# A change to a kernel

A Trainium2 kernel in Tile. Each change is traced through the code before it is run; then its result is given, and at the end why.

## The inputs

From the reference program:

~~~python
D_MODEL = 1024
BATCH = 1
SEQ = 256
DEPTH = 1
GRID_W = 64
CTX_LEN = 256
HGRN_HEADS = 4
HGRN_DK = 128
HGRN_DV = 128
HGRN_W = HGRN_HEADS * HGRN_DK
GLA_HEADS = 4
GLA_DK = 64
GLA_DV = 128
GLA_WK = GLA_HEADS * GLA_DK
GLA_WV = GLA_HEADS * GLA_DV
GLA_GATE_RANK = 16
GLA_GATE_NORMALIZER = 16.0
CHUNK = 64
IN_SIZES = (HGRN_W, HGRN_W, HGRN_W, HGRN_W, HGRN_W,
            GLA_WK, GLA_WK, GLA_WV, GLA_GATE_RANK, GLA_GATE_RANK, GLA_WV,
            D_MODEL, D_MODEL)
IN_DIM = sum(IN_SIZES)
N_EXPERTS = 32
TOP_K = 4
D_EXPERT = 1024
SWIGLU_LIMIT = 7.0
SWIGLU_ALPHA = 1.702
MOE_BLOCK = 256
NORM_EPS = 1e-6
kernel_name = "hybrid_hgrn2_gla_moe_prefix_dit"
_drawn_inputs = setup_inputs
def setup_inputs(seed: int = 0) -> dict:
    key = jax.random.key(seed)
    ks = jax.random.split(key, 27)
    nrm = lambda k, shape, s: jax.random.normal(k, shape, jnp.float32) * s
    gain = lambda k, shape: 1.0 + 0.02 * jax.random.normal(k, shape, jnp.float32)
    D, E, F = D_MODEL, N_EXPERTS, D_EXPERT
    return {
        "x": nrm(ks[0], (BATCH, SEQ, D), 1.0),
        "c": nrm(ks[1], (BATCH, D), 1.0),
        "ctx": nrm(ks[2], (BATCH, CTX_LEN, D), 1.0),
        "c_ctx": nrm(ks[3], (D,), 1.0),
        "w_ada": nrm(ks[4], (DEPTH, D, 6 * D), 0.5 * D ** -0.5),
        "b_ada": nrm(ks[5], (DEPTH, 6 * D), 0.01),
        "g_pre_mix": gain(ks[6], (DEPTH, D)),
        "g_post_mix": gain(ks[7], (DEPTH, D)),
        "g_pre_ffn": gain(ks[8], (DEPTH, D)),
        "g_post_ffn": gain(ks[9], (DEPTH, D)),
        "w_in": nrm(ks[10], (DEPTH, D, IN_DIM), D ** -0.5),
        "hgrn_lb": nrm(ks[11], (DEPTH + 1, 2, HGRN_W), 0.1),
        "hgrn_norm_w": gain(ks[12], (DEPTH, HGRN_DV)),
        "gla_gk_w2": nrm(ks[13], (DEPTH, 2, GLA_GATE_RANK, GLA_WK), GLA_GATE_RANK ** -0.5),
        "gla_gk_b": nrm(ks[14], (DEPTH, 2, GLA_WK), 0.1),
        "gla_norm_w": gain(ks[15], (DEPTH, GLA_DV)),
        "w_up_a": nrm(ks[16], (DEPTH, HGRN_W, D), HGRN_W ** -0.5),
        "w_up_b": nrm(ks[17], (DEPTH, GLA_WV, D), GLA_WV ** -0.5),
        "w_o": nrm(ks[18], (DEPTH, D, D), D ** -0.5),
        "w_router": nrm(ks[19], (DEPTH, D, E), D ** -0.5),
        "b_router": nrm(ks[20], (DEPTH, E), 0.01),
        "w_gate": nrm(ks[21], (DEPTH, E, D, F), D ** -0.5),
        "b_gate": nrm(ks[22], (DEPTH, E, F), 0.01),
        "w_up": nrm(ks[23], (DEPTH, E, D, F), D ** -0.5),
        "b_up": nrm(ks[24], (DEPTH, E, F), 0.01),
        "w_down": nrm(ks[25], (DEPTH, E, F, D), F ** -0.5),
        "b_down": nrm(ks[26], (DEPTH, E, D), 0.01),
    }
def setup_inputs(seed=0):
    import zlib
    import numpy as np
    out = dict(_drawn_inputs(seed))
    spreads = {}
    factors = {'g_post_mix': 4.354,
     'g_post_ffn': 8.0,
     'hgrn_norm_w': 7.767,
     'gla_norm_w': 4.674,
     'b_router': 2.9,
     'b_gate': 8.0,
     'b_up': 8.0,
     'b_down': 8.0}
    for name, (base, spread) in spreads.items():
        noise = np.random.default_rng([zlib.crc32(name.encode()), seed]).standard_normal(out[name].shape)
        drawn = base * np.exp(spread * noise) if base else spread * noise
        out[name] = __import__('jax').numpy.asarray(drawn.astype(out[name].dtype))
    for name, factor in factors.items():
        out[name] = (out[name] * factor).astype(out[name].dtype)
    return out
~~~

## The kernel

This version passes the check below. Parts that the changes do not touch are left out, as marked.

~~~python
from contextlib import ExitStack
import concourse.bass as bass
import concourse.tile as tile
from concourse import mybir
from concourse.masks import make_identity
from concourse._compat import with_exitstack
F32 = mybir.dt.float32
F32R = mybir.dt.float32r
I32 = mybir.dt.int32
BF16 = mybir.dt.bfloat16
U32 = mybir.dt.uint32
AF = mybir.ActivationFunctionType
ALU = mybir.AluOpType
AX = mybir.AxisListType
ENG = mybir.EngineType
PSUM = bass.MemoryType.PSUM
P = 128
D = 1024
KT = D // P
L = 256
T = 512
NB = T // P
EPS = 1e-6
NE = 32
SLOTS = 64
BASE = 32
UNIT = 2048
URGENT = 2000
RING_A = 4
RING_B = 8
RING_C = 4
RING_X = 2
RING_D = 3
REST = 12
WARM = 21
# ... lines 36 to 38 left out
CLOCK_N = 2
CLOCK_E = 29
BLOCKS = (0, 2, 1, 3)
C_ZB, C_IA, C_OGA, C_QB, C_VB, C_R, C_OGB, C_MGA, C_MGB = (
    1024, 1536, 2048, 2560, 3072, 3584, 3616, 4128, 5152)
@with_exitstack
def kernel_body(
# ... lines 46 to 50 left out
    out,
    dbg=None,
):
    nc = tc.nc
    dbg = dbg or (lambda name, ap: None)
    def bcast_row(ap, n):
        return bass.AP(tensor=ap.tensor, offset=ap.offset, ap=[[0, P], [1, n]])
    def mm(o, a, b, start, stop):
        nc.tensor.matmul(o, lhsT=a, rhs=b, start=start, stop=stop, skip_group_check=True)
    def mm3(o, a, b, start, stop):
        mm(o, a[0], b[0], start, False)
        mm(o, a[0], b[1], False, False)
        mm(o, a[1], b[0], False, stop)
    def tr(o, i, n=P):
        nc.tensor.transpose(o, i, ident[:n, :n])
    const = ctx.enter_context(tc.tile_pool(name="const", bufs=1, side="left"))
    rings = [ctx.enter_context(tc.tile_pool(name="ring_a", bufs=RING_A, side="left"))]
    slots = [0] * RING_A
    scan_ctx = ExitStack()
    scan = scan_ctx.enter_context(tc.tile_pool(name="scan", bufs=1, side="left"))
    mix_ctx, mid_ctx = ExitStack(), ExitStack()
    mix = mix_ctx.enter_context(tc.tile_pool(name="mix", bufs=1, side="right"))
    mid = mid_ctx.enter_context(tc.tile_pool(name="mid", bufs=1, side="right"))
    ps_ctx = ExitStack()
    pb = ps_ctx.enter_context(tc.tile_pool(name="pb", bufs=3, space=PSUM))
    px = ps_ctx.enter_context(tc.tile_pool(name="px", bufs=2, space=PSUM))
    psc = ps_ctx.enter_context(tc.tile_pool(name="psc", bufs=1, space=PSUM))
    po = ps_ctx.enter_context(tc.tile_pool(name="po", bufs=2, space=PSUM))
    stream = []
    loaded = {}
    at = {"load": 0, "take": 0, "done": 0, "turn": 0, "bank": 0, "until": 0}
    def cols(key, w, c0, n=256):
        stream.append((key, w[:, c0:c0 + n].rearrange("(kt p) n -> p kt n", p=P)))
    def rows_(key, w, k0, n):
        stream.append((key, w[k0 * P:(k0 + n) * P, :].rearrange("(kt p) n -> p kt n", p=P)))
    def load_more():
        while at["load"] < min(at["done"] + len(slots), at["until"]):
            key, src = stream[at["load"]]
            pool = rings[slots[at["turn"] % len(slots)]]
            at["turn"] += 1
            t = pool.tile([P, UNIT], F32, name="wt")
            v = t[:, :src.shape[1] * src.shape[2]].rearrange("p (k n) -> p k n", k=src.shape[1])
            nc.sync.dma_start(v, src)
            loaded[key] = v
            at["load"] += 1
    def ring(name, n):
        return ctx.enter_context(tc.tile_pool(name=name, bufs=n, side="left", reuse_waits="tile"))
    def grow(pool, n):
        rings.append(pool)
        slots[:] = [len(rings) - 1] * n + slots[at["turn"] % len(slots):] + slots[:at["turn"] % len(slots)]
        at["turn"] = 0
    def take(key, hold=False):
        assert stream[at["take"]][0] == key, (stream[at["take"]][0], key)
        if not hold:
            at["done"] = at["take"]
        load_more()
        at["take"] += 1
        return loaded.pop(key)
    def both(name, w, c0):
        for h in range(2):
            cols(f"{name}{h}", w, c0 + 256 * h)
    def ada_col(j, h):
        cols(f"ada{j}{h}", w_ada[0], 512 * j + 256 * h)
    later = [(j, h) for j in (6, 7, 8, 9, 4, 5, 10, 11) for h in range(2)]
    spread = {}
    def unit(name, h, w, c0, ada=0):
        cols(f"{name}{h}", w, c0 + 256 * h)
        spread[f"{name}{h}"] = [later.pop(0) for _ in range(min(ada, len(later)))]
        for j, i in spread[f"{name}{h}"]:
            ada_col(j, i)
# ... lines 121 to 132 left out
    def expert_units(nm, e):
        w = {"g": w_gate, "u": w_up, "d": w_down}[nm]
        for k in range(4):
            if nm == "d" and e == NE - 1:
                cols(f"{nm}{e}{k}", w[0, e], 256 * BLOCKS[k])
            else:
                rows_(f"{nm}{e}{k}", w[0, e], 2 * k, 2)
# ... lines 140 to 150 left out
    x_sb = mid.tile([P, 2, D], F32, name="v_a")
    ctx_sb = mid.tile([P, 2, D], F32, name="v_b")
    c_rows, b_rows, rows = (scan.tile([P, 4, P], F32, name=nm, bufs=b)[:n, 0]
                            for nm, b, n in (("ks", 2, 16), ("ks", 2, 56), ("w2", 1, 44)))
    def row_load(eng, t, r0, src):
        n = src.shape[1] // P
        return eng.dma_start(t[r0:r0 + n, :], src[0].rearrange("(r n) -> r n", n=P))
    ada_first = w_ada[0, :, 0:2 * D].rearrange("(kt p) (b c n) -> c p b kt n", p=P, b=2, n=P)
    ada_w = {}
    def ada_load(k):
        ada_w[k] = scan.tile([P, UNIT], F32, name=f"sp{k % 2}").rearrange("p (b kt n) -> p b kt n", b=2, kt=KT)
        for b in range(2):
            nc.sync.dma_start(ada_w[k][:, b], ada_first[k, :, b])
    def allow(n):
        at["until"] = n
        load_more()
# ... lines 167 to 175 left out
    ones_h = const.tile([P, P], BF16, name="ones_h")
    nc.vector.memset(ones_h, 1.0)
    half = const.tile([P, 8], F32, name="half")
    nc.vector.memset(half, -0.5)
    ident = const.tile([P, P], F32, name="ident")
# ... lines 181 to 183 left out
    cst = scan.tile([P, KT, 32], F32, name="cst")
    nc.gpsimd.memset(cst, 0.0)
    sel2 = const.tile([P, 2], F32, name="sel2")
# ... lines 187 to 189 left out
    warm_to = po.tile([P, 512], F32, name="po")
    def warm(n):
        for _ in range(n):
            mm(warm_to, ones_h, ones_h[:, 0:1].to_broadcast([P, 512]), True, True)
    def rsqrt_mean(dst, ss, n):
        nc.vector.tensor_scalar(dst, ss, 1.0 / n, EPS, op0=ALU.mult, op1=ALU.add)
        nc.gpsimd.tensor_tensor(dst, dst, half[:, :dst.shape[1]], op=ALU.pow)
    def turned(rows_t, n, name, pool):
        ps = px.tile([P, 4, P], F32, name="px")
        tr(ps[:, 0, 0:n], rows_t, n)
        t = pool.tile([P, n], F32, name=name)
        nc.vector.tensor_copy(t, ps[:, 0, 0:n])
        return t
    rs_t = [scan.tile([P, 1], F32, name="rs", bufs=4) for _ in range(4)]
    xn = [scan.tile([P, D], F32, name=nm) for nm in ("kt20", "kt21", "qt0", "qt1")]
    xn_t = [scan.tile([P, KT // 2, T], F32, name=nm) for nm in ("lf", "cum")]
    def norm(i):
        src = tokens[i][0][:, tokens[i][1]]
        ss = scan.tile([P, 1], F32, name="ss", bufs=4)
        nc.scalar.activation(xn[i], src, AF.Square, accum_out=ss)
        rsqrt_mean(rs_t[i], ss, D)
    def scaled(i, on_act=False):
        src = tokens[i][0][:, tokens[i][1]]
        if on_act:
            nc.scalar.activation(xn[i], src, AF.Copy, scale=rs_t[i])
        else:
            nc.vector.tensor_scalar(xn[i], src, rs_t[i], None, op0=ALU.mult)
    turns = {}
    def turn(s, p, pool, name):
        pt = turns[s, p] = pool.tile([P, 2, L], F32, name=name)
        for k in range(2):
            for t in range(2):
                tr(pt[:, k, t * P:(t + 1) * P], xn[2 * s + t][:, (2 * p + k) * P:(2 * p + k + 1) * P])
    def keep(s, p, eng):
        eng(xn_t[p // 2][:, 2 * (p % 2):2 * (p % 2) + 2, s * L:(s + 1) * L], turns[s, p])
# ... lines 225 to 230 left out
    csig = scan.tile([P, 16], F32, name="csig")
# ... lines 232 to 253 left out
    a1_b = scan.tile([P, KT], F32, name="a1_b")
# ... lines 255 to 264 left out
    mod = const.tile([P, 48, 2], F32, name="mod")
    mod_k = mod.rearrange("p (b k) s -> p b k s", k=KT)
    a1 = scan.tile([P, KT, 2], F32, name="a1")
    h_hi = [(mix, mid)[s].tile([P, KT, L], F32R, name=f"h_hi{s}") for s in range(2)]
    h_lo = [(mix, mid)[s].tile([P, KT, L], F32R, name=f"h_lo{s}") for s in range(2)]
    first = {}
    def ada_product(k):
        ps = px.tile([P, 512], F32, name="px")
        for i in range(KT):
            g = 32 * (i % 4)
            mm(ps[g:g + 32, 0:256], cst[:, i, :], ada_w[k][:, :, i], i < 4, i >= 4)
        ar = mix.tile([P, 256], F32, name="ar", bufs=2)
        nc.scalar.copy(ar, ps[:, 0:256])
        return ar
    def modulate(k, ar):
        pc = px.tile([P, 512], F32, name="px")[:, :4].rearrange("p (b s) -> p b s", b=2)
# ... lines 281 to 285 left out
        h = scan.tile([P, 2, L], F32, name="r_t")
# ... lines 287 to 292 left out
    def first_split(k, parts=(512, 0)):
        if k not in first:
            first[k] = [take(f"first{k}", hold=True)] + [mix.tile([P, 1, 1024], F32R, name=nm, bufs=3)[:, 0]
                                                         for nm in ("whi", "wlo")]
        w, hi, lo = first[k]
        for c0 in parts:
            c_ = slice(c0, c0 + 512)
            act_free = nc.scalar.copy(hi[:, c_], w[:, 0, c_])
            nc.vector.tensor_sub(lo[:, c_], w[:, 0, c_], hi[:, c_].bitcast(F32))
        at["done"] = k + 1
        return act_free
    def first_products(k, todo, by_part=False):
        steps = []
        for m, st in todo:
            half_ = st if m >= 4 else m % 2
            o = (acc_z[m - 4] if m >= 4 else acc_q[m // 2])[:, half_ * L:(half_ + 1) * L]
            _, hi, lo = (w if w is first[k][0] else w[:, m * P:(m + 1) * P] for w in first[k])
            for i, (a, b) in enumerate(((hi, h_hi[st]), (hi, h_lo[st]), (lo, h_hi[st]))):
                steps.append((i, (o, a, b[:, k], k == 0 and half_ == 0 and i == 0, k == KT - 1 and i == 2)))
        for _, args in sorted(steps, key=lambda x: x[0]) if by_part else steps:
            mm(*args)
# ... lines 314 to 326 left out
    acc_z = [pb.tile([P, 512], F32, name="pb") for _ in range(3)] + [psc.tile([P, 512], F32, name="psc")]
    acc_q = [po.tile([P, 512], F32, name="po") for _ in range(2)]
# ... lines 329 to 351 left out
    ones = scan.tile([P, P], F32, name="ones")
    nc.vector.memset(ones, 1.0)
    mask_f = scan.tile([P, P], F32, name="mask_f")
    mask_b = scan.tile([P, P], F32, name="mask_b")
# ... lines 356 to 359 left out
    iota_s = const.tile([P, SLOTS], F32, name="iota_s")
# ... lines 361 to 363 left out
    before_h = const.tile([P, P], BF16, name="before_h")
    nc.gpsimd.affine_select(out=before_h, in_=ones_h, pattern=[[1, P]], compare_op=ALU.is_ge, fill=0.0,
                            base=-1, channel_multiplier=-1)
    rmask = scan.tile([P, T], F32, name="rmask")
    nc.vector.memset(rmask, 1.0)
    nc.vector.memset(rmask.rearrange("p (b t) -> p b t", t=P)[:, :, 0:1], 0.0)
    pm = [scan.tile([P, 4, P], F32, name=f"pm{d}") for d in range(2)]
# ... lines 371 to 373 left out
    c_silu = const.tile([P, KT], F32, name="c_silu")
    nc.vector.tensor_copy(c_silu, cst[:, :, 0])
    zero_h = const.tile([P, 1], BF16, name="zero_h")
    nc.vector.memset(zero_h, 0.0)
    one = const.tile([P, 1], F32, name="one")
# ... lines 379 to 382 left out
    def gate_gain(i):
        gc = const.tile([P, KT], F32, name="gc", bufs=2)
        nc.vector.tensor_mul(gc, mod[:, 16 + 24 * i:24 + 24 * i, 0], gains[:, i])
        return gc
    def gate_rows(gc, ps, dst, halves=(0, 1)):
        for g in halves:
            pg = ps()
            for k in range(4):
                mm(pg[:, k * P:(k + 1) * P], gc[:, 4 * g + k:4 * g + k + 1].to_broadcast([P, P]), ident, True, True)
            nc.scalar.copy(dst[:, g * 512:(g + 1) * 512], pg)
    unfinished = []
    def finish_ada():
        while unfinished:
            j, h, part = unfinished.pop(0)
            pc = px.tile([P, 4, P], F32, name="px")
            for cc in range(2):
                mm(pc[:, 0, cc:cc + 1], part[:, cc * P:(cc + 1) * P], one, True, True)
            s = slice(4 * j + 2 * h, 4 * j + 2 * h + 2)
            nc.vector.tensor_add(mod[:, s, 0], pc[:, 0, 0:2], bada_t[:, s])
    def between(key):
        finish_ada()
        for j, h in spread[key]:
            w = take(f"ada{j}{h}")
            part = mix.tile([P, 256], F32, name="ar", bufs=2)
            nc.vector.tensor_scalar(part, w[:, 0], c_silu[:, 0:1], None, op0=ALU.mult)
            for k in range(1, KT):
                nc.vector.scalar_tensor_tensor(part, w[:, k], c_silu[:, k:k + 1], part, op0=ALU.mult, op1=ALU.add)
            unfinished.append((j, h, part))
    def split(src):
        kk, n = src.shape[1:]
        pairs = []
        with tc.high_priority(offset=URGENT):
            for k0 in range(0, kk, kk // 2):
                hi, lo = (mix.tile([P, kk // 2, n], F32R, name=nm, bufs=3) for nm in ("whi", "wlo"))
                s = src[:, k0:k0 + kk // 2]
                nc.scalar.copy(hi, s)
                nc.vector.tensor_sub(lo, s, hi.bitcast(F32))
                pairs += [(hi[:, k], lo[:, k]) for k in range(kk // 2)]
        return pairs
    lbv = lbraw.rearrange("p (l m) -> p l m", l=2)
    lmax = scan.tile([P, 8], F32, name="lmax")
    nc.vector.tensor_max(lmax, lbv[:, 0], lbv[:, 1])
    lexp = scan.tile([P, 2, 8], F32, name="lexp")
    nc.vector.tensor_sub(lexp, lbv, lmax.unsqueeze(1).to_broadcast([P, 2, 8]))
    nc.scalar.activation(lexp, lexp, AF.Exp)
    lsum = scan.tile([P, 8], F32, name="lsum")
    nc.vector.tensor_add(lsum, lexp[:, 0], lexp[:, 1])
    nc.vector.reciprocal(lsum, lsum)
    lb = scan.tile([P, 8], F32, name="lb")
    oml = scan.tile([P, 8], F32, name="oml")
    nc.vector.tensor_mul(lb, lexp[:, 0], lsum)
    nc.vector.tensor_scalar(oml, lb, -1.0, 1.0, op0=ALU.mult, op1=ALU.add)
    def proj_t(key, both_streams, evac):
        w = split(take(key))
        n = 2 if both_streams else 1
        for m in range(2):
            ps = pb.tile([P, 512], F32, name="pb")
# ... lines 440 to 447 left out
    def proj_m(key, ntok, evac):
        w = split(take(key))
        for t in range(ntok):
            ps = pb.tile([P, 512], F32, name="pb")
            o = ps[:, :256]
            s = slice((t % 2) * P, (t % 2 + 1) * P)
            for k in range(KT):
                mm3(o, (h_hi[t // 2][:, k, s], h_lo[t // 2][:, k, s]), w[k], k == 0, k == KT - 1)
            with tc.high_priority(offset=URGENT):
                evac(t, o)
        between(key)
    def decays(d, lf, n, kt, kk, q_t, esc, kscale):
        cum = scan.tile([P, 4, T], F32, name="cum")
# ... lines 461 to 469 left out
        tot = scan.tile([P, 4, NB], F32, name="tot")[:, :n]
        ref = scan.tile([P, 4, NB], F32, name="ref")[:, :n]
        wx = scan.tile([P, 3, n], F32, name="wx")
# ... lines 473 to 495 left out
        qt = scan.tile([P, n, L], F32, name=f"qt{d}" if n == 4 else "qt2")
        nc.scalar.activation(qt, cum[:, :n, 0:L], AF.Exp, scale=-esc)
        nc.scalar.activation(cum[:, :n], cum[:, :n], AF.Exp, scale=esc)
        ws = scan.tile([P, 3, n], F32, name=f"ws{n}{d}")
# ... lines 500 to 509 left out
        qz = scan.tile([P, 2, 2, L], F32, name=("q_a", "qz1")[d])
# ... lines 511 to 516 left out
    q_a = scan.tile([P, 4, L], F32, name="q_a")
    br_a = []
    for d in range(2):
        sp = scan.tile([P, 4, T], F32, name=f"sp{d}")
        lf = scan.tile([P, 4, T], F32, name="lf")
        def evac_z(g, o):
            nc.scalar.activation(sp[:, g], o, AF.Sigmoid, scale=-1.0)
            nc.scalar.activation(lf[:, g], o, AF.Sigmoid)
# ... lines 525 to 538 left out
    v_a = mid.tile([P, NB, 512], F32, name="v_a")
    for h in range(2):
        proj_m(f"ia{h}", NB, lambda t, o: nc.scalar.copy(v_a[:, t, h * 256:(h + 1) * 256], o))
    def states(br, n, v):
# ... lines 543 to 545 left out
        for d in range(2):
            kt, _, ws = br[d]
            first, second = (0, 1) if d == 0 else (1, 0)
            def keys_t(b):
                pt = px.tile([P, 4, P], F32, name="px")
                for g in range(n):
                    tr(pt[:, g], kt[:, g, b * P:(b + 1) * P])
                ks = scan.tile([P, 4, P], F32, name="ks", bufs=2)
                nc.scalar.copy(ks[:, :n], pt[:, :n])
                return ks
            def outer(blocks):
                kss = [keys_t(b) for b in blocks]
                p_ = px.tile([P, 4, P], F32, name="px")
                for g in range(n):
                    for i, b in enumerate(blocks):
                        for hh in range(gw):
                            hs = slice(m * hh, m * hh + m)
                            h = g * gw + hh
                            mm(p_[hs, g, :], kss[i][:, g, hs], v[:, b, h * P:(h + 1) * P],
                               i == 0, i == len(blocks) - 1)
                return p_[:, :n]
            def wb(i):
                return ws[:, i].unsqueeze(2).to_broadcast([P, n, P])
            sc_ = outer((2, 3))
            s1 = scan.tile([P, n, P], F32, name=f"s1{d}")
            s2 = scan.tile([P, n, P], F32, name=f"s2{d}")
# ... lines 572 to 574 left out
            t_ = scan.tile([P, n, P], F32, name="ks", bufs=2)
# ... lines 576 to 579 left out
    def outputs(br, n, v, st, b):
        gw = 4 // n
        o = po.tile([P, 4, P], F32, name="po")
        ts_ = slice(b * P, (b + 1) * P)
        for d in range(2):
            kt, qt, _ = br[d]
            sc_ = psc.tile([P, 4, P], F32, name="psc")
# ... lines 587 to 597 left out
    def gates(nm, nw):
        g_ = mid.tile([P, 2, 512], F32, name="og")
        nwb = scan.tile([P, P], F32, name="nw", bufs=2)
# ... lines 601 to 603 left out
            def evac(t, o):
                s = g_[:, t, h * 256:(h + 1) * 256]
                nc.scalar.activation(s, o, AF.Sigmoid)
                nc.vector.tensor_mul(s, s, o)
                s = s.rearrange("p (h v) -> p h v", v=P)
                nc.gpsimd.tensor_tensor(s, s, nwb.unsqueeze(1).to_broadcast([P, 2, P]), op=ALU.mult)
            proj_m(f"{nm}{h}", 2, evac)
        return g_
    def readout(hl, o, b, gate):
        sq = scan.tile([P, 4, P], F32, name="ks", bufs=2)
        nc.scalar.activation(sq, o, AF.Square)
        ss = scan.tile([P, 4], F32, name="ss4", bufs=2)
        nc.vector.tensor_reduce(ss, sq, axis=AX.X, op=ALU.add)
        rs = scan.tile([P, 4], F32, name="rs4", bufs=2)
        rsqrt_mean(rs, ss, P)
        y = scan.tile([P, 4, P], F32, name="ks", bufs=2)
        nc.vector.tensor_tensor(y, o, rs.unsqueeze(2).to_broadcast([P, 4, P]), op=ALU.mult)
        nc.vector.tensor_tensor(y, y, gate[:, b].rearrange("p (h v) -> p h v", v=P), op=ALU.mult)
        pt = px.tile([P, 4, P], F32, name="px")
# ... lines 623 to 627 left out
    def merge_gate(nm, name):
        dst = mid.tile([P, KT, L], F32, name=name)
        for n in range(2):
            for h in range(2):
                def evac(m, o):
                    nc.scalar.activation(dst[:, 4 * n + 2 * h + m], o, AF.Sigmoid)
                proj_t(f"{nm}{n}{h}", False, evac)
        return dst
    st_a = states(br_a, 4, v_a)
    q_b = scan.tile([P, 2, L], F32, name="q_b")
    k_b = scan.tile([P, 2, T], F32, name="k_b")
    proj_t("qkb0", False, lambda m, o: nc.scalar.activation(q_b[:, m], o, AF.Copy, scale=0.125))
    proj_t("qkb1", True, lambda m, o: nc.scalar.copy(k_b[:, m], o))
    w_r = scan.tile([P, KT * 32], F32, name="w_r").rearrange("p (k n) -> p k n", k=KT)
    with tc.issue_after(act_free.ins):
        nc.scalar.dma_start(w_r, w_in[0, :, C_R:C_R + 32].rearrange("(kt p) n -> p kt n", p=P))
    w2 = scan.tile([P, 4, P], F32, name="w2").rearrange("p (d i) n -> p d (i n)", d=2)
# ... lines 645 to 649 left out
    ps = pb.tile([P, 512], F32, name="pb")
# ... lines 651 to 657 left out
    r_t = scan.tile([P, 2, L], F32, name="r_t").rearrange("p s t -> p (s t)")
    nc.scalar.copy(r_t, ps)
    br_b = []
    for d in range(2):
        al = scan.tile([P, 4, T], F32, name="lf")
        ab = scan.tile([P, 4, T], F32, name="cum")
        for g in range(2):
            ps = pb.tile([P, 512], F32, name="pb")
# ... lines 666 to 671 left out
        kt2 = scan.tile([P, 2, T], F32, name=f"kt2{d}")
        br_b.append(decays(d, al, 2, kt2, k_b, q_b, 1.0 / 16.0, None))
    v_b = mid.tile([P, NB, 512], F32, name="v_b")
# ... lines 675 to 677 left out
    y_a = mid.tile([P, 2, 4, L], F32R, name="h_hi1")
# ... lines 679 to 683 left out
    y_b = mid.tile([P, 2, 4, L], F32R, name="h_lo1")
# ... lines 685 to 689 left out
    late = ctx.enter_context(tc.tile_pool(name="late", bufs=1, side="left"))
    ring_x = ring("ring_x", RING_X)
    scratch, x_again = (ring_x.tile([P, UNIT], F32, name="wt") for _ in range(RING_X))
# ... lines 693 to 698 left out
    cb = late.tile([P, NE], F32, name="cb")
    nc.scalar.dma_start(cb, bcast_row(b_router[0], NE))
    brows = []
    for bsrc in (b_gate, b_up):
        brow = mix.tile([P, 2, P], F32, name="ar", bufs=2)
# ... lines 704 to 706 left out
    for nm, brow in zip(("bg", "bu"), brows):
        bt = late.tile([P, 256], F32, name=nm)
        pt = px.tile([P, 4, P], F32, name="px")
# ... lines 710 to 714 left out
    a2 = late.tile([P, KT], F32, name="a2")
# ... lines 716 to 718 left out
    gate_rows(gate_gain(0), lambda: pb.tile([P, 512], F32, name="pb"), gt1)
    pl = psc.tile([P, 4, P], F32, name="psc")
# ... lines 721 to 724 left out
    def logits(pl, src, n):
        pt = px.tile([P, 2, 2, P], F32, name="px")
        for k in range(2):
            for t in range(2):
                tr(pt[:, k, t], src[:, t, (2 * n + k) * P:(2 * n + k + 1) * P])
        tt = mix.tile([P, 2, 2, P], F32, name="tt")
        nc.scalar.copy(tt[:, 0], pt[:, 0])
        nc.vector.tensor_copy(tt[:, 1], pt[:, 1])
        for k in range(2):
            for t in range(2):
                mm(pl[:, t, :NE], tt[:, k, t], wr[:, 2 * n + k], n + k + t == 0, n + k + t == 5)
    pl = psc.tile([P, 4, P], F32, name="psc")
    for n in range(4):
        logits(pl, x1, n)
    sx = late.tile([P, 2], F32, name="sx")
    for t in range(2):
        sq = mix.tile([P, D], F32, name="whi", bufs=3)
        nc.scalar.activation(sq, x1[:, t], AF.Square, accum_out=sx[:, t:t + 1])
    lgx = late.tile([P, 2, NE], F32, name="lgx")
    nc.vector.tensor_copy(lgx, pl[:, 0:2, :NE])
    m_hi = mix.tile([P, KT, L], F32R, name="h_hi0")
    m_lo = mix.tile([P, KT, L], F32R, name="h_lo0")
    for i, (mg, y) in enumerate(((mga, y_a), (mgb, y_b))):
        for n in range(2):
            w = split(take(f"up{'ab'[i]}{n}"))
            for m in range(4):
                ps = pb.tile([P, 512], F32, name="pb")
# ... lines 752 to 764 left out
    mo = xn2 = late.tile([P, 2, D], F32, name="xn2")
    sums = late.tile([P, 3, 2, 4], F32, name="sums")
    pl = psc.tile([P, 4, P], F32, name="psc")
    for n in range(4):
        w = split(take(f"wo{n}"))
        nn = slice(n * 256, (n + 1) * 256)
        for t in range(2):
            ps = pb.tile([P, 512], F32, name="pb")
# ... lines 773 to 776 left out
            with tc.high_priority(offset=URGENT):
                nc.vector.tensor_mul(mo[:, t, nn], o, gt1[:, nn])
                sq = mix.tile([P, 256], F32, name="ar", bufs=2)
                nc.scalar.activation(sq, o, AF.Square, accum_out=sums[:, 0, t, n:n + 1])
                sq = mix.tile([P, 256], F32, name="ar", bufs=2)
                nc.scalar.activation(sq, mo[:, t, nn], AF.Square, accum_out=sums[:, 1, t, n:n + 1])
                sq = mix.tile([P, 256], F32, name="ar", bufs=2)
# ... lines 784 to 788 left out
    warm_to = px.tile([P, 512], F32, name="px")
    warm_x = mix.tile([P, 1], BF16, name="warm")
    with nc.allow_low_precision("not used"):
        nc.gpsimd.tensor_copy(warm_x, sums[:, 0, 1, 3:4])
    for _ in range(WARM):
        mm(warm_to, ones_h, warm_x.to_broadcast([P, 512]), True, True)
    ssum = late.tile([P, 3, 2], F32, name="ssum")
    nc.vector.tensor_reduce(ssum, sums, axis=AX.X, op=ALU.add)
    rs = const.tile([P, 2], F32, name="rs2", bufs=2)
    rsqrt_mean(rs, ssum[:, 0], D)
    rs2 = const.tile([P, 2], F32, name="rs2", bufs=2)
# ... lines 800 to 807 left out
    lg = late.tile([P, 2, NE], F32, name="lg")
    for t in range(2):
        nc.vector.scalar_tensor_tensor(lgx[:, t], pl[:, t, :NE], rs[:, t:t + 1], lgx[:, t], op0=ALU.mult, op1=ALU.add)
        nc.vector.scalar_tensor_tensor(lg[:, t], lgx[:, t], rs2[:, t:t + 1], cb, op0=ALU.mult, op1=ALU.add)
        nc.scalar.activation(xn2[:, t], mo[:, t], AF.Copy, scale=rs2[:, t:t + 1])
    dbg("lg", lg)
    top = late.tile([P, 2, 8], F32, name="top")
    idx = mix.tile([P, 2, 8], U32, name="idx")
# ... lines 816 to 818 left out
    idf = mix.tile([P, 2, 4], F32, name="idf")
    nc.vector.tensor_copy(idf, idx[:, :, 0:4])
    hit = late.tile([P, 4 * SLOTS], F32, name="s_first").rearrange("p (k e) -> p k e", k=8)
# ... lines 822 to 824 left out
    sel = late.tile([P, 2, NE], BF16, name="sel")
    with nc.allow_low_precision("zeros and ones"):
        nc.vector.tensor_reduce(sel, hit.rearrange("p (t k) e -> p t e k", k=4), axis=AX.X, op=ALU.add)
    pp = psc.tile([P, 4, P], F32, name="psc")
# ... lines 829 to 833 left out
    pos = late.tile([P, 2, NE], F32, name="pos")
    nc.vector.scalar_tensor_tensor(pos, pp[:, 0:2, :NE], 1000.0, sel, op0=ALU.add, op1=ALU.mult)
    nc.vector.tensor_scalar(pos, pos, -1000.0, None, op0=ALU.add)
    s_first = late.tile([P, 4 * SLOTS], F32, name="s_first")[:, :2 * BASE].rearrange("p (t s) -> p t s", t=2)
    for t in range(2):
        nc.vector.tensor_scalar(s_first[:, t], iota_s[:, :BASE], pos[:, t, 0:1], None, op0=ALU.is_equal)
    n_tok = late.tile([1, NE], F32, name="n_tok")
    nc.vector.tensor_copy(n_tok, pp[0:1, 2, :NE])
    dbg("pos", pos)
    ps_ctx.close()
    mix_ctx.close()
    ctx.enter_context(tc.manual_schedule())
    moe = ctx.enter_context(tc.tile_pool(name="moe", bufs=1, side="right"))
    qa = ctx.enter_context(tc.tile_pool(name="qa", bufs=1, space=PSUM))
    q_ = ctx.enter_context(tc.tile_pool(name="q_", bufs=1, space=PSUM))
    qx = ctx.enter_context(tc.tile_pool(name="qx", bufs=1, space=PSUM))
    qt_ = ctx.enter_context(tc.tile_pool(name="qt_", bufs=1, space=PSUM))
# ... lines 851 to 853 left out
    acc = [[qa.tile([P, 512], F32, name=f"acc{t}{q}") for q in range(2)] for t in range(2)]
    def first(e):
        return SLOTS if e == NE - 1 else BASE
    def one_hot(e):
        s = moe.tile([P, 2 * SLOTS], F32, name="oh", bufs=2)[:, :2 * first(e)].rearrange("p (t s) -> p t s", t=2)
        for t in range(2):
            nc.vector.tensor_scalar(s[:, t], iota_s[:, :first(e)], pos[:, t, e:e + 1], None, op0=ALU.is_equal)
        return s
    def one_hot_more(e, off):
        for t in range(2):
            nc.vector.tensor_scalar(s_more[:, t], iota_s, float(off), pos[:, t, e:e + 1], op0=ALU.add,
                                    op1=ALU.is_equal)
    def bank(turn=True):
        at["bank"] ^= turn
        return q_.tile([P, 512], F32, name=f"q{int(at['bank'])}")
    have = {}
    def warm(n):
        to = qx.tile([P, 512], F32, name="qx")
        for _ in range(n):
            mm(to, ones_h, ones_h.unsqueeze(1).to_broadcast([P, 4, P]), True, True)
    def held(key):
        if key not in have:
            have[key] = take(key, hold=True)
        return have[key]
    def values(ap, lo, hi, more_engines=()):
        return {en: nc.values_load(ap, engines=(en,), min_val=lo, max_val=hi,
                                   skip_runtime_bounds_check_because="made of comparisons")
                for en in (ENG.PE, ENG.Activation, ENG.DVE) + more_engines}
    def released():
        at["done"] = at["take"]
        load_more()
    def keep_clock(ps, e):
        for _ in range(CLOCK_N if e >= CLOCK_E else 0):
            n = ps.shape[1]
            mm(ps, zero_h.to_broadcast([P, P]), ones_h[:, 0:1].to_broadcast([P, n]), False, False)
    def products(ps, x_, nm, e, ns, wts, between=None, more_slots=False):
        n = D * ns // P
        if wts is not held:
            return wts(ps, x_, nm, e)
        if nm == "d" and (ns < SLOTS or e == NE - 1):
            m = SLOTS // ns
            for j in range(8):
                q, h, k0 = (j // 4, j // 2 % 2, j % 2 * 4) if e == NE - 1 else (j % 2, 0, j // 2 * 2)
                w = wts(f"{nm}{e}{BLOCKS.index(j // 2) if e == NE - 1 else j // 2}")
                for k in range(k0, k0 + (4 if e == NE - 1 else 2)):
                    g = slice((q * m + k % m) * ns, (q * m + k % m + 1) * ns)
                    if e == NE - 1:
                        mm(ps[g, h * 256:(h + 1) * 256], x_(k), w[:, k], k < m, k >= KT - m)
                    else:
                        mm(ps[g], x_(k), w[:, k % 2, q * 512:(q + 1) * 512], k < m, k >= KT - m)
                if j in (1, 3, 5) and e < NE - 1 and not more_slots:
                    keep_clock(ps, e)
                if j == 3 and between:
                    between()
            return
        for j in range(4):
            w = wts(f"{nm}{e}{j}")
            for k in range(2 * j, 2 * j + 2):
                for q in range(P // ns):
                    mm(ps[q * ns:(q + 1) * ns, :n], x_(k), w[:, k % 2, q * n:(q + 1) * n], k == 0, k == KT - 1)
            if j < 3 and not more_slots:
                keep_clock(ps[:, :n], e)
            if j == 1 and between:
                between()
    def hidden(i, x_, ns, e, wts, dst, tag="", between=None):
        ps = bank(not tag)
        products(ps, x_, "gu"[i], e, ns, wts, between, bool(tag))
        dst = dst()[:, :D * ns // P]
        nc.scalar.copy(dst, ps[:, :D * ns // P])
        return dst
    def turned(v, i, e):
        c = v.shape[1] // P
        q = KT // c
        pt = qt_.tile([P, 4, P], F32, name="qt_")[:, :c]
        for cc in range(c):
            tr(pt[:, cc], v[:, cc * P:(cc + 1) * P])
        b = bias_t[i].rearrange("p (e q c) -> p e c q", q=q, c=c)[:, e]
        nc.vector.tensor_tensor(v.rearrange("p (c q s) -> p c q s", c=c, q=q),
                                pt.rearrange("p c (q s) -> p c q s", q=q),
                                b.unsqueeze(3).to_broadcast([P, c, q, P // q]), op=ALU.add)
    def short(dt=F32):
        return moe.tile([P, 512], dt, name="short")
    def y_more(dt=F32):
        return moe.tile([P, 512], dt, name="y_more")
    def gate(g, e):
        turned(g, 0, e)
        nc.vector.tensor_scalar(g, g, 7.0, None, op0=ALU.min)
        sg = short()[:, :g.shape[1]]
        nc.scalar.activation(sg, g, AF.Sigmoid, scale=1.702)
        nc.vector.tensor_mul(g, g, sg)
    def up(dst, u, g, e):
        turned(u, 1, e)
        nc.vector.tensor_scalar(u, u, 7.0, -7.0, op0=ALU.min, op1=ALU.max)
        nc.vector.scalar_tensor_tensor(dst, u, 1.0, g, op0=ALU.add, op1=ALU.mult)
    def turn_slots(s, e):
        ns = s.shape[2]
        pt = qx.tile([P, 512], F32, name="qx").rearrange("p (k s) -> p k s", k=4)
        for t in range(2):
            for q in range(P // ns):
                mm(pt[q * ns:(q + 1) * ns, t], s[:, t], ident, True, True)
        for t in range(2):
            for q in range(P // ns):
                mm(pt[q * ns:(q + 1) * ns, 2, 0:1], s[:, t], wgt[:, t, e:e + 1], t == 0, t == 1)
        return pt
    def slots_first(s, e):
        pt = turn_slots(s, e)
        st = moe.tile([P, 2, P], F32R, name="st")
        nc.scalar.copy(st, pt[:, 0:2])
        ws = moe.tile([P, 1], F32, name="ws")
        nc.vector.tensor_copy(ws, pt[:, 2, 0:1])
        return st, ws
    def down(act, e, wts, ws, dst, between=None):
        n = act.shape[1]
        py = bank(bool(between))
        a = act.rearrange("p (c q s) -> p c q s", c=n // P, q=D // n)
        products(py, lambda k: a[:, k % (n // P), k // (n // P)], "d", e, P * n // D, wts, between, not between)
        hi, lo = dst()
        ws = ws()
        nc.scalar.activation(hi, py, AF.Copy, scale=ws[:, 0:1])
        nc.vector.scalar_tensor_tensor(lo, py, ws[:, 0:1], hi.bitcast(F32), op0=ALU.mult, op1=ALU.subtract)
        return [hi, lo]
    def new_y():
        y = moe.tile([P, 2, 512], F32R, name="y")
        return y[:, 0], y[:, 1]
    def scatter(ys, st):
        for t in range(2):
            for y in ys:
                for q in range(2):
                    r = slice(q * SLOTS, (q + 1) * SLOTS)
                    mm(acc[t][q], st[r, t], y[r], False, True)
    g_more = [moe.tile([P, 512], F32, name=f"g_more{i}") for i in range(2)]
    x_more = moe.tile([P, KT * SLOTS], F32, name="x_more")
    s_more = moe.tile([P, 2, SLOTS], F32, name="s_more")
    st_more = moe.tile([P, 2, P], F32R, name="st_more")
    ws_more = moe.tile([P, 1], F32, name="ws_more")
    def blocks(v, ns):
        return v[:, :KT * ns].rearrange("p (c q s) -> p c q s", q=P // ns, s=ns)
    def gather_rows(s, pg):
        ns = s.shape[2]
        n = D * ns // P
        for t in range(2):
            for j in range(P // ns):
                mm(pg[j * ns:(j + 1) * ns, :n], s[:, t], xn2[:, t, j * n:(j + 1) * n], t == 0, t == 1)
        rows = short()[:, :n]
        nc.scalar.copy(rows, pg[:, :n])
        return rows
    def turn_rows(rows, v):
        c, q, ns = v.shape[1:]
        pt = qt_.tile([P, 4, P], F32, name="qt_")[:, :c]
        for cc in range(c):
            tr(pt[:, cc], rows[:, cc * P:(cc + 1) * P])
        a, b = (z.rearrange("p (q c) -> p c q", q=q).unsqueeze(3).to_broadcast([P, c, q, ns]) for z in (a2, sh2))
        nc.vector.tensor_tensor(v, pt.rearrange("p c (q s) -> p c q s", q=q), a, op=ALU.mult)
        nc.vector.tensor_tensor(v, v, b, op=ALU.add)
        return v
    def slots_more(s, e, st, ws):
        pt = turn_slots(s, e)
        nc.scalar.copy(st, pt[:, 0:2])
        nc.vector.tensor_copy(ws, pt[:, 2, 0:1])
    def step_more(step, e, s, g, wts, st, ws):
        ns = s.shape[2]
        v = blocks(x_more, ns)
        def x_(k):
            return v[:, k % v.shape[1], k // v.shape[1]]
        if step == 0:
            turn_rows(gather_rows(s, bank(False)), v)
            gate(hidden(0, x_, ns, e, wts, lambda: g, "o"), e)
        elif step == 1:
            slots_more(s, e, st, ws)
            up(g, hidden(1, x_, ns, e, wts, short, "o"), g, e)
        else:
            scatter(down(g, e, wts, lambda: ws, lambda: (short(F32R), y_more(F32R))), st)
    def overflow(x_, *steps):
        e = x_.e
        for arm in tc.Switch(x_.tiles, 3, hint=f"o{e}{steps[0]}"):
            if arm:
                ns = SLOTS // 2 * arm
                for step in steps:
                    step_more(step, e, s_more[:, :, :ns], g_more[e % 2][:, :D * ns // P], held, st_more, ws_more)
    def all_the_rest(g):
        v = values(rest, 0, 1, (ENG.Pool,))
        src = dict(g=w_gate, u=w_up, d=w_down)
        buf = moe.tile([P, 2, 512], F32, name="y").rearrange("p a n -> p (a n)")
        def again(ps, x_, nm, e):
            for k in range(KT):
                nc.gpsimd.dma_start(buf, src[nm][0, e, k * P:(k + 1) * P, :])
                for q in range(2):
                    mm(ps[q * SLOTS:(q + 1) * SLOTS], x_(k), buf[:, q * 512:(q + 1) * 512], k == 0, k == KT - 1)
        st, ws = moe.tile([P, 2, P], F32R, name="st"), moe.tile([P, 1], F32, name="ws")
        for arm in tc.Switch(v, 2):
            if arm == 0:
                continue
            for e in range(NE):
                for off in range(first(e) + SLOTS, L, SLOTS):
                    one_hot_more(e, off)
                    for step in range(3):
                        step_more(step, e, s_more, g, again, st, ws)
    def new_xt():
        return moe.tile([P, KT * BASE], F32, name="xt", bufs=2)
    ahead = [s_first, gather_rows(s_first, bank(False))]
    warm(2)
    ahead.append(turn_rows(ahead[1], blocks(new_xt(), BASE)))
    bd = moe.tile([P, 2, 512], F32, name="y")[:NE]
    for h in range(2):
        nc.scalar.dma_start(bd[:, h], b_down[0, :, h * 512:(h + 1) * 512])
    more = late.tile([1, NE], I32, name="more")
    more_f = late.tile([1, 2, NE], F32, name="more_f")
    rest = late.tile([1, 1], I32, name="rest")
    nc.vector.tensor_scalar(n_tok[:, NE - 1:], n_tok[:, NE - 1:], float(first(0) - first(NE - 1)), None, op0=ALU.add)
    for i, n in enumerate((BASE, BASE + SLOTS // 2)):
        nc.vector.tensor_scalar(more_f[:, i], n_tok, float(n), None, op0=ALU.is_gt)
    nc.vector.tensor_add(more, more_f[:, 0], more_f[:, 1])
    nc.vector.tensor_scalar(more_f[:, 0], n_tok, float(BASE + SLOTS), None, op0=ALU.is_gt)
    nc.vector.tensor_reduce(rest, more_f[:, 0], axis=AX.X, op=ALU.max)
    rs2_inv = const.tile([P, 2], F32, name="rs2_inv")
    nc.vector.reciprocal(rs2_inv, rs2)
    gain_ffn = gate_gain(1)
    wgt = late.tile([P, 2, NE], F32, name="wgt")
    wsum = late.tile([P, 2], F32, name="wsum")
    nc.vector.tensor_tensor(wgt, lg, top[:, :, 0:1].to_broadcast([P, 2, NE]), op=ALU.subtract)
    nc.scalar.activation(wgt, wgt, AF.Exp)
    nc.vector.tensor_mul(wgt, wgt, sel)
    nc.vector.tensor_reduce(wsum, wgt, axis=AX.X, op=ALU.add)
    nc.vector.reciprocal(wsum, wsum)
    nc.vector.tensor_tensor(wgt, wgt, wsum.unsqueeze(2).to_broadcast([P, 2, NE]), op=ALU.mult)
    dbg("wgt", wgt)
    wt_t = y_more()[:NE, 0:2 * P].rearrange("p (t n) -> p t n", t=2)
    def turn_weights():
        pt = qt_.tile([P, 4, P], F32, name="qt_")
        for t in range(2):
            tr(pt[:NE, t], wgt[:, t])
        nc.vector.tensor_copy(wt_t, pt[:NE, 0:2])
    def start_acc():
        for t in range(2):
            for h in range(2):
                mm(acc[t][h], wt_t[:, t], bd[:, h], True, True)
    def expect(x_, step):
        if x_:
            tc.switch_hint(x_.tiles, 3, label=f"o{x_.e}{step}")
    class Expert:
        pass
    def new(name):
        return lambda: moe.tile([P, D * BASE // P], F32, name=name)
    def spare():
        assert at["load"] == len(stream)
        t = rings[slots[at["turn"] % len(slots)]].tile([P, UNIT], F32, name="wt")
        at["turn"] += 1
        return t
    last = None
    for e in range(NE):
        cur = Expert()
        cur.e = e
        cur.s, _, xt = ahead
        def x_(k, xt=xt):
            return xt[:, k % xt.shape[1], k // xt.shape[1]]
        def before_gate():
            cur.tiles = values(more[0:1, e:e + 1], 0, 2)
            expect(cur, 0)
            if last:
                up(last.u, last.u, last.g, last.e)
            else:
                turn_weights()
            one_hot_more(e, first(e))
        cur.g = hidden(0, x_, first(e), e, held, new("g") if e < NE - 1 else lambda: g_last, between=before_gate)
        def after_gate():
            expect(last, 2)
            last.st, last.ws = slots_first(last.s, last.e)
            gate(cur.g, cur.e)
        def after_down():
            expect(cur, 1)
            if last:
                scatter(last.y, last.st)
            else:
                gate(cur.g, cur.e)
            if e < NE - 1:
                ahead.append(gather_rows(ahead[0], qx.tile([P, 512], F32, name="qx")))
            if not last:
                start_acc()
        if e == NE - 1:
            break
        overflow(cur, 0)
        released()
        if last:
            last.y = down(last.u, last.e, held, lambda: last.ws, new_y, between=after_gate)
            overflow(last, 2)
            released()
        ahead = [one_hot(e + 1)]
        xt = new_xt()
        if e == NE - 2:
            last_t = spare()
            gt2, g_last, xt = last_t[:, :D], last_t[:, D:D + 512], last_t[:, D + 512:]
        cur.u = hidden(1, x_, first(e), e, held, new("u"), between=after_down)
        ahead.append(turn_rows(ahead[1], blocks(xt, first(e + 1))))
        overflow(cur, 1)
        released()
        if e == REST:
            all_the_rest(g_more[1 - e % 2])
        last = cur
    st = late.tile([P, 4 * SLOTS], F32, name="s_first").rearrange("p (t n) -> p t n", t=2)
    ws = const.tile([P, 1], F32, name="ws")
    def after_last_gate():
        after_gate()
        pt = turn_slots(cur.s, e)
        nc.scalar.copy(st, pt[:, 0:2])
        nc.vector.tensor_copy(ws, pt[:, 2, 0:1])
        gate_rows(gain_ffn, lambda: qx.tile([P, 512], F32, name="qx"), gt2, (0,))
    res = spare().rearrange("p (t n) -> p t n", t=2)
    u_last = spare()
    cur.u = hidden(1, x_, first(e), e, held, lambda: u_last, between=after_last_gate)
    def after_up():
        up(cur.u, cur.u, cur.g, cur.e)
        gate_rows(gain_ffn, lambda: qx.tile([P, 512], F32, name="qx"), gt2, (1,))
    last.y = down(last.u, last.e, held, lambda: last.ws, new_y, between=after_up)
    w = [held(f"d{e}{n}") for n in range(4)]
    overflow(last, 2)
    overflow(cur, 0, 1, 2)
    x1 = xn2
    for t in range(2):
        nc.gpsimd.tensor_scalar(x1[:, t], xn2[:, t], rs2_inv[:, t:t + 1], None, op0=ALU.mult)
    ss = const.tile([P, 2, 4], F32, name="ss4")
    rs = const.tile([P, 2], F32, name="rs2", bufs=2)
    a = cur.u.rearrange("p (c q s) -> p c q s", c=4, q=2)
    def add_last(n, y):
        nn = slice(256 * n, 256 * (n + 1))
        sums = [acc[t][n // 2][:, 256 * (n % 2):256 * (n % 2 + 1)] for t in range(2)]
        for t in range(2):
            mm(sums[t], st[:, t], y, False, True)
        sg = short()
        for t in range(2):
            sq = sg[:, 256 * t:256 * (t + 1)]
            nc.scalar.activation(sq, sums[t], AF.Square, accum_out=ss[:, t, n:n + 1])
            nc.vector.tensor_mul(res[:, 1 - t, nn], sums[1 - t], gt2[:, nn])
    ys = y_more()
    before = None
    for i, n in enumerate(BLOCKS):
        ps = bank()
        for k in range(KT):
            r = slice(SLOTS * (k % 2), SLOTS * (k % 2 + 1))
            mm(ps[r, :256], a[:, k % 4, k // 4], w[i][:, k], k < 2, k >= KT - 2)
        y = ys[:, 256 * (i % 2):256 * (i % 2 + 1)]
        nc.scalar.activation(y, ps[:, :256], AF.Copy, scale=ws[:, 0:1])
        if before:
            add_last(*before)
        else:
            scatter(last.y, last.st)
        before = n, y
# ... lines 1200 to 1208 left out
_INS = ["x", "c", "ctx", "c_ctx", "w_ada", "b_ada", "g_pre_mix", "g_post_mix", "g_pre_ffn", "g_post_ffn",
        "w_in", "hgrn_lb", "hgrn_norm_w", "gla_gk_w2", "gla_gk_b", "gla_norm_w", "w_up_a", "w_up_b", "w_o",
        "w_router", "b_router", "w_gate", "b_gate", "w_up", "b_up", "w_down", "b_down"]
def kernel(**inputs):
# ... lines 1213 to 1219 left out
    for name in _INS:
        a = _np.ascontiguousarray(inputs[name])
        arrays[f"in_{name}_dram"] = a
        args.append(nc.dram_tensor(f"in_{name}_dram", a.shape, _mybir.dt.from_np(a.dtype),
                                   kind="ExternalInput").ap())
    args.append(nc.dram_tensor("out_0_dram", (1, 256, 1024), _mybir.dt.float32, kind="ExternalOutput").ap())
# ... lines 1226 to 1230 left out
~~~

## The check

Each version is built for the chip and then run in the instruction-level simulator with its race detector on. The run must end, and the outputs must be finite and agree with the reference within bounds. A version can fail by a data race, a semaphore race, a deadlock, NaN or inf, wrong values, a read of memory that it has not written, or a refusal by the build. The simulator fills memory that was never written with NaN and refuses most reads of bytes that still belong to an earlier tile. Tile gives a tile its slot at its first write; tiles of one tag take their slots in the order in which the code first writes them, while other ready work may be reordered; a deadlock over slots is found when the kernel is built.

## Change 1, to the kernel above

~~~diff
--- before.py
+++ after.py
@@ -24,6 +24,7 @@
 NE = 32
 SLOTS = 64
 BASE = 32
+WIDE = 30
 UNIT = 2048
 URGENT = 2000
 RING_A = 4
@@ -853,7 +854,7 @@
     load_more()
     acc = [[qa.tile([P, 512], F32, name=f"acc{t}{q}") for q in range(2)] for t in range(2)]
     def first(e):
-        return SLOTS if e == NE - 1 else BASE
+        return SLOTS if e >= WIDE else BASE
     def one_hot(e):
         s = moe.tile([P, 2 * SLOTS], F32, name="oh", bufs=2)[:, :2 * first(e)].rearrange("p (t s) -> p t s", t=2)
         for t in range(2):
@@ -883,7 +884,7 @@
         at["done"] = at["take"]
         load_more()
     def keep_clock(ps, e):
-        for _ in range(CLOCK_N if e >= CLOCK_E else 0):
+        for _ in range(CLOCK_N if CLOCK_E <= e < WIDE else 0):
             n = ps.shape[1]
             mm(ps, zero_h.to_broadcast([P, P]), ones_h[:, 0:1].to_broadcast([P, n]), False, False)
     def products(ps, x_, nm, e, ns, wts, between=None, more_slots=False):
@@ -1049,17 +1050,17 @@
                     for step in range(3):
                         step_more(step, e, s_more, g, again, st, ws)
     def new_xt():
-        return moe.tile([P, KT * BASE], F32, name="xt", bufs=2)
+        return moe.tile([P, KT * SLOTS], F32, name="xt", bufs=2)
     ahead = [s_first, gather_rows(s_first, bank(False))]
     warm(2)
-    ahead.append(turn_rows(ahead[1], blocks(new_xt(), BASE)))
+    ahead.append(turn_rows(ahead[1], blocks(new_xt(), first(0))))
     bd = moe.tile([P, 2, 512], F32, name="y")[:NE]
     for h in range(2):
         nc.scalar.dma_start(bd[:, h], b_down[0, :, h * 512:(h + 1) * 512])
     more = late.tile([1, NE], I32, name="more")
     more_f = late.tile([1, 2, NE], F32, name="more_f")
     rest = late.tile([1, 1], I32, name="rest")
-    nc.vector.tensor_scalar(n_tok[:, NE - 1:], n_tok[:, NE - 1:], float(first(0) - first(NE - 1)), None, op0=ALU.add)
+    nc.vector.tensor_scalar(n_tok[:, WIDE:], n_tok[:, WIDE:], float(first(0) - first(NE - 1)), None, op0=ALU.add)
     for i, n in enumerate((BASE, BASE + SLOTS // 2)):
         nc.vector.tensor_scalar(more_f[:, i], n_tok, float(n), None, op0=ALU.is_gt)
     nc.vector.tensor_add(more, more_f[:, 0], more_f[:, 1])
@@ -1068,7 +1069,7 @@
     rs2_inv = const.tile([P, 2], F32, name="rs2_inv")
     nc.vector.reciprocal(rs2_inv, rs2)
     gain_ffn = gate_gain(1)
-    wgt = late.tile([P, 2, NE], F32, name="wgt")
+    wgt = late.tile([P, 2, NE], F32, name="lgx")
     wsum = late.tile([P, 2], F32, name="wsum")
     nc.vector.tensor_tensor(wgt, lg, top[:, :, 0:1].to_broadcast([P, 2, NE]), op=ALU.subtract)
     nc.scalar.activation(wgt, wgt, AF.Exp)
@@ -1093,7 +1094,7 @@
     class Expert:
         pass
     def new(name):
-        return lambda: moe.tile([P, D * BASE // P], F32, name=name)
+        return lambda: moe.tile([P, 512 if name == "g" else D * BASE // P], F32, name=name)
     def spare():
         assert at["load"] == len(stream)
         t = rings[slots[at["turn"] % len(slots)]].tile([P, UNIT], F32, name="wt")
@@ -1140,9 +1141,9 @@
         ahead = [one_hot(e + 1)]
         xt = new_xt()
         if e == NE - 2:
-            last_t = spare()
+            last_t, u_wide = spare(), spare()
             gt2, g_last, xt = last_t[:, :D], last_t[:, D:D + 512], last_t[:, D + 512:]
-        cur.u = hidden(1, x_, first(e), e, held, new("u"), between=after_down)
+        cur.u = hidden(1, x_, first(e), e, held, new("u") if e < WIDE else lambda: u_wide, between=after_down)
         ahead.append(turn_rows(ahead[1], blocks(xt, first(e + 1))))
         overflow(cur, 1)
         released()
~~~

### Trace

1. Hunks in order.
 - `WIDE = 30` is a new constant.
 - `first(e)` gives 64 slots for e = 30 and 31, where it gave 64 only for 31.
 - `keep_clock` runs only for `CLOCK_E <= e < WIDE`, so for e = 29.
 - `new_xt` becomes [P, 512], two buffers; the first use is `blocks(new_xt(), first(0))`.
 - `n_tok[:, WIDE:]` has two columns shifted by 32 - 64 = -32.
 - `wgt` takes tag "lgx" in `late`.
 - `new("g")` becomes [P, 512]; "u" stays [P, 256].
 - At e = 30, `last_t, u_wide = spare(), spare()` takes two ring tiles; `cur.u` for e = 30 goes to `u_wide`.

2. Do the shapes hold for e = 30? `one_hot(30)` is [P, 2, 64] inside an "oh" tile of 128 columns. `gather_rows` has n = 512, two q groups, and one full bank of `qx`. `blocks(xt, 64)` views 512 columns as c = 4, q = 2, s = 64, which the wider `new_xt` covers. For e < 30, `v[:, :KT * ns]` takes 256 of 512 columns, all written by `turn_rows`. Closed.

3. Does `products` choose the right path? For "d" at e = 30, `ns < SLOTS or e == NE - 1` is false, so the general loop runs: `w[:, k % 2, q * n:(q + 1) * n]` with n = 512. `expert_units` loads d30 by `rows_(..., 2 * k, 2)`, which is [p, 2, 1024], matching. Output rows 64q to 64q+63 hold feature half q. `turn_slots` with ns = 64 writes two copies of the one-hot, and `scatter` reads `st[r, t]` with r of 64 rows. In `down`, n = 512 gives `a` with c = 4, q = 2, s = 64 and `P * n // D` = 64. The mathematics agrees.

4. Counts: `one_hot_more(30, 64)` starts after the 64 first slots. Subtracting 32 from columns 30 and 31 makes the thresholds 32, 64 and 96 stand for 64, 96 and 128 tokens. `all_the_rest` (partly left out) starts at `first(e) + SLOTS` = 128. Consistent.

5. `wgt` under "lgx": same shape, one buffer. The last printed use of `lgx` writes `lg` from it, and `wgt`'s first write reads `lg`, later in the code. The slot is freed before that write. Closed.

6. Space. Growth is 2048 (xt) + 1024 (g) - 256 (wgt) = 2816 bytes. Is the total near the limit? The constants give 4 + 8 + 4 + 2 + 3 = 21 ring tiles of 8192 = 172032. `moe`: oh 1024, short 2048, y_more 2048, st 1024, y 4096, g_more 4096, x_more 2048, s_more 512, st_more 1024, xt 4096, g 2048, u 1024, two small 64, making 25152. Visible `late` is about 13152: xn2 8192, bg and bu 2048, s_first 1024, the rest small. Visible `const` is about 2300, with some sizes inferred. The sum is about 212640 against 208 KiB = 212992, the usable size the Trainium skill's SBUF page gives as approximate. It appears to fit with a few hundred bytes; some tiles are in left-out lines, so a refusal stays possible. A twenty-second ring tile could not fit.

7. How many ring slots are free when the two spares are taken? The takes run in the order g30, d29, u30, g31, u31, d30, d31, four units each, and `take` asserts that order. At e = 30, after `down(last.u, last.e, ...)` and `overflow(last, 2)`, `released()` sets `at["done"]` to the index of u300. The units from there are u30, g31, u31, d30, d31: 20. `spare` asserts `at["load"] == len(stream)`, which in the passing version already demands at least 20 slots. The grow calls are left out, but only the full sum 21 of the constants reaches 20, and step 6 excludes 22. So 20 slots hold loaded units not yet finished and exactly one, that of d293, is free.

8. Which slots do the spares name? With `at["turn"]` just past the load of d313, the first spare addresses the slot position loaded 21 units earlier, d293: free. The second addresses the next position, which holds u300. Before the change only the first was taken here; `res` and `u_last` came after the loop, when u30 was finished.

9. When is u300 released? Its first readers are the matmuls in `hidden(1, x_, first(e), e, held, ...)`. Are they its last? `overflow(cur, 1)` calls `step_more` with `held`, whose step 1 runs `hidden(1, x_, ns, e, wts, short, "o")`, and `held` returns the same tile from `have`. The reads lie in the Switch arms, whatever arm is taken at run time, so u300 to u303 remain live through `overflow(cur, 1)`.

10. When does `u_wide` need its slot? Tile gives it at the first write, not at `spare()`: `nc.scalar.copy(dst, ps[:, :D * ns // P])` at the end of `hidden`. That write stands before `overflow(cur, 1)`. `last_t` is first written by `turn_rows(ahead[1], blocks(xt, first(e + 1)))`, also before `overflow(cur, 1)`.

11. Could the first-write order rescue it? `u_wide` is written before `last_t`. If both spares fall in one pool, `u_wide` takes d293's slot and `last_t` must wait for another slot of that pool. If they fall in different pools, `last_t` has d293's slot and `u_wide` waits in the pool of u300. The other slots there hold u30 or later units, which are read at or after `overflow(cur, 1)`. Either way two tiles need slots and one is free.

12. Could `overflow(cur, 1)` run earlier? Its step 1 comes after `hidden` in code, in a Switch treated as a unit under `tc.manual_schedule()`. Its ACT and DVE work follows the two first writes on those same engines: the ACT copy precedes the ACT copies in the arm, and the DVE `turn_rows` precedes the DVE work in the arm. So the write waits for a release that depends on instructions behind it. The cycle is closed on every schedule.

13. Remaining places: `keep_clock` at e = 29 still has a started bank, and its removal for 30 and 31 takes no dependence with it. `res` and `u_last` after the loop move one position on, to slots of finished u30 units, which adds nothing.

14. Weighing: values, indices and the reused "lgx" tag agree. The slot cycle is certain if the ring has 21 slots, which the assertion and the space sum support. The space refusal is only possible, since the left-out tiles decide a margin of a few hundred bytes. The forecast is a deadlock over ring slots, found when the kernel is built: the second spare at e = 30 needs a slot whose u30 tile is still read by `overflow(cur, 1)`.

Verdict before the run: it deadlocks (chance of passing: 8 in 100).

### Result

The version deadlocked.

~~~text
DeadlockException: Deadlock detected!
Tile wt_32674 (needed by I-32731, InstTensorCopy from kernel.py::923) is waiting for a slot of tag 'wt' (without tag= or offset=, a tile's tag is its name) of pool 'ring_c' (bufs=4); all of that tag's slots are held by wt_31823, wt_32008, wt_32010, wt_32012.
If the tiles on a line above must be live at the same time, raise bufs= for their tag or give some of them another tag.
  line 1227, in kernel: with _tile.TileContext(nc) as tc:
~~~

## Trying a fix

Steps 8 to 12 found this. `wt_32674`, needed by the copy `I-32731`, is likely `u_wide`; `ring_c`'s four slots are held. A repair needs 512 columns outside u30's slots: `last_t` has them once expert 31's input uses the widened `new_xt()`.

~~~diff
--- before.py
+++ after.py
@@ -1142,6 +1142,6 @@
         xt = new_xt()
         if e == NE - 2:
-            last_t, u_wide = spare(), spare()
-            gt2, g_last, xt = last_t[:, :D], last_t[:, D:D + 512], last_t[:, D + 512:]
+            last_t = spare()
+            gt2, g_last, u_wide = last_t[:, :D], last_t[:, D:D + 512], last_t[:, D + 512:]
         cur.u = hidden(1, x_, first(e), e, held, new("u") if e < WIDE else lambda: u_wide, between=after_down)
         ahead.append(turn_rows(ahead[1], blocks(xt, first(e + 1))))
~~~

One spare at e = 30 takes d293's slot, whose readers all precede the copy. `res` and `u_last` return to their earlier positions. The `xt` tag has two buffers of 512 columns: expert 30's input keeps one, and expert 29's is finished. No bytes are added, so the few hundred bytes of estimated margin stay. A wrong value in the wide expert is the remaining risk; a pass is likelier. Chance of passing: 77 in 100.

The patched version passed the check.

The run confirms that one spare at e = 30 removes the slot cycle, and that the widened tiles fit and the values agree in this check; the patched version was not run on a chip. The patch cures the fault: `u_wide` keeps 64 slots for expert 30 without a second ring tile. Of the change only the second spare is given up. No run tested the hunks alone, so none is proven singly.

## Why change 1 failed

Rule: a tile gets its slot at its first write and keeps it until its last access. When every slot of its tag is held by a tile with a reader that must come after that first write, the write can never be ordered.

Before the change, the u of expert 30 came from `new("u")` in `moe`, and only one spare was taken before `overflow(cur, 1)`.

On a chip. The build stops while the instructions are being ordered, so no program exists and nothing reaches a chip.

The trace in hindsight. Steps 7 to 10 decided it, and they hold. The recount agrees: 1 + 5 × 4 = 21 units from d293 to d313; the growth is 2048 + 1024 - 256 = 2816 bytes. The message supports step 11's different-pool case.

Step 4 calls `all_the_rest` "partly left out"; the function is printed whole, and its range does start at `first(e) + SLOTS`, so the step's conclusion stands.

Step 7 inferred 21 slots from the constants, because the `grow` calls are left out; step 12's account of the Switch under `tc.manual_schedule()` was also partly a guess. The printed code gives a firmer reason for the same order: the arm's `hidden` calls `bank(False)` and so takes the same one-buffer tag of `q_`, and its products, which read u30, must wait for the copy into `u_wide`. Step 6's doubt about space is settled: the patched version keeps the same pools and tile sizes and passes.

To carry over. When a change takes one more scratch tile from a ring of streamed weights, count the loaded units not yet finished at that point and check whether every slot of the next turn's pool is held by a tile that still has readers, conditional arms included, which must come after the new tile's first write.
